# Rework of the score and output matmul layouts: padded shifted key weights, 64x64 output tiles, matching value selection, eviction and store patterns, and relocated engine alignment calls

A Trainium2 kernel in Tile, reviewed for correctness before it was run.

## The reference

~~~python
import numpy as np
def setup_inputs():
    batch, heads, seq, dim = (8, 12, 1024, 64)
    return {'Q': np.random.randn(batch, heads, seq, dim).astype(np.float32), 'K': np.random.randn(batch, heads, seq, dim).astype(np.float32), 'V': np.random.randn(batch, heads, seq, dim).astype(np.float32), 'stride': 64}
def reference(Q: np.ndarray, K: np.ndarray, V: np.ndarray, stride: int) -> np.ndarray:
    batch, heads, seq, dim = Q.shape
    scale = 1.0 / np.sqrt(dim)
    result = np.zeros_like(V)
    for i in range(seq):
        attend_positions = np.arange(0, seq, stride)
        q = Q[:, :, i:i + 1, :].copy()
        k = K[:, :, attend_positions, :].copy()
        v = V[:, :, attend_positions, :].copy()
        scores = np.einsum('bhqd,bhkd->bhqk', q, k) * scale
        weights = np.exp(scores - np.max(scores, axis=-1, keepdims=True))
        weights = weights / (np.sum(weights, axis=-1, keepdims=True) + 1e-10)
        result[:, :, i, :] = np.einsum('bhqk,bhkd->bhqd', weights, v)[:, :, 0, :]
    return result.astype(np.float32)
import numpy as _np_drawn
_drawn = setup_inputs
def setup_inputs():
    _np_drawn.random.seed(228257001)
    return _drawn()
~~~

## The kernel before

This version passed the check below.

~~~python
import dataclasses
import math
from contextlib import ExitStack
import concourse.bass as bass
import concourse.tile as tile
from concourse import bass_utils, mybir
from concourse._compat import with_exitstack
FP32 = mybir.dt.float32
BF16 = mybir.dt.bfloat16
I16 = mybir.dt.int16
I32 = mybir.dt.int32
AF = mybir.ActivationFunctionType
ALU = mybir.AluOpType
def _ap_with(ap: bass.AP, new_ap, extra_offset: int = 0) -> bass.AP:
    return dataclasses.replace(
        ap, ap=[list(p) for p in new_ap], offset=ap.offset + extra_offset
    )
def _copy(nc, out: bass.AP, in_: bass.AP):
    sides = [
        mybir.BassSymbolicTensorAccessPattern(
            ap=side.ap, dtype=side.dtype, bass_ap=side,
            is_dma=True, for_custom_bir_dma=True,
        )
        for side in (in_, out)
    ]
    return nc.sync.add_instruction(
        mybir.InstDMACopy(
            name=nc.get_next_instruction_name(), engine=mybir.EngineType.SP,
            ins=sides[:1], outs=sides[1:], queue="qSPDynamicHW",
            mode="Copy",
        )
    )
class Program:
    ENGINES = ("PE", "DVE", "ACT", "POOL", "SP")
    def __init__(self, nc, tc):
        self.nc, self.tc, self.ops = nc, tc, []
        self.writer, self.readers = {}, {}
    def op(self, engine, fn, reads=(), writes=(), after=(), lane=None, gate=None, gates=(), looped=False, late=False, last=False):
        i = len(self.ops)
        deps, own = set(after), set()
        for k in reads:
            deps.add(self.writer.get(k))
            own.add(self.writer.get(k))
        for k in writes:
            deps.update(self.readers.get(k, ()))
            deps.add(self.writer.get(k))
            own.add(self.writer.get(k))
        deps.discard(None)
        for k in reads:
            self.readers.setdefault(k, []).append(i)
        for k in writes:
            self.writer[k], self.readers[k] = i, []
        self.ops.append(dict(
            engine=engine, fn=fn, lane=lane or engine, deps=deps, own=own,
            gate=gate, gates=gates, last=last, late=late, looped=looped or engine == "PE",
        ))
        return i
    def plan(self):
        known = {e: {} for e in self.ENGINES}
        before = {e: {} for e in self.ENGINES}
        signals = set()
        carriers = {}
        for i, o in enumerate(self.ops):
            if o["gate"]:
                carriers.setdefault(o["gate"], []).append(i)
        def learn(e, d):
            for k, v in self.ops[d]["done"].items():
                known[e][k] = max(known[e].get(k, -1), v)
        for i, o in enumerate(self.ops):
            e, waits, gate_waits = o["engine"], [], list(o["gates"])
            for gate, n in o["gates"]:
                assert carriers[gate][n - 1] < i, (i, gate, n)
                learn(e, carriers[gate][n - 1])
            for d in sorted(o["deps"], reverse=True):
                p = self.ops[d]
                if p["lane"] == e and (e == "PE" or d not in o["own"]):
                    continue
                if known[e].get(p["lane"], -1) >= d:
                    continue
                assert not o["looped"], ("needs more gates", i, e, d, p["lane"])
                while d is not None and self.ops[d]["gate"]:
                    later = (j for j in range(d + 1, i) if self.ops[j]["lane"] == p["lane"])
                    d = next(later, None)
                if d is None:
                    d = self.ops.index(p)
                    gate_waits.append((p["gate"], carriers[p["gate"]].index(d) + 1))
                else:
                    waits.append(d)
                learn(e, d)
            o["waits"], o["gates"] = waits, gate_waits
            signals.update(waits)
            done = dict(known[e])
            if o["lane"] == e:
                for k, v in before[e].items():
                    done[k] = max(done.get(k, -1), v)
                before[e] = done
            done[o["lane"]] = i
            o["done"] = done
        counts = {}
        for i, o in enumerate(self.ops):
            transfer = o["lane"] != o["engine"]
            o["step"] = 16 if transfer else int(i in signals or o["looped"] or o["last"])
            if o["gate"]:
                assert not transfer and i not in signals, (i, o)
                o["step"] = 0
            assert o["step"] or o["gate"] or not o["looped"], (i, o)
            if o["step"]:
                counts[o["lane"]] = counts.get(o["lane"], 0) + o["step"]
            o["count"] = counts.get(o["lane"], 0)
        return counts, list(carriers)
    def put(self, o, sems, gates, less):
        engine = self.engines[o["engine"]]
        for gate, n in o["gates"]:
            engine.wait_ge(gates[gate], n - less.get(gate, 0))
        for d in o["waits"]:
            p = self.ops[d]
            engine.wait_ge(sems[p["lane"]], p["count"])
        r = o["fn"]()
        if o["gate"]:
            r.then_inc(gates[o["gate"]], 1)
        elif o["step"]:
            r.then_inc(sems[o["lane"]], o["step"])
    def rest(self, sems, gates, less):
        for o in self.ops:
            if o["late"]:
                self.put(o, sems, gates, less)
    def emit(self, loops):
        nc = self.nc
        engines = self.engines = {
            "PE": nc.tensor, "DVE": nc.vector, "ACT": nc.scalar,
            "POOL": nc.gpsimd, "SP": nc.sync,
        }
        counts, names = self.plan()
        sems = {lane: nc.alloc_semaphore(f"at_{lane}") for lane in counts}
        gates = {name: nc.alloc_semaphore(f"gate_{name}") for name in names}
        with self.tc.tile_critical(no_gpsimd_drain=True):
            for e, at in (("ACT", 0), ("DVE", 0), ("POOL", 120)):
                engines[e].addr_align(128, offset=at, max_nops=0)
            for o in self.ops:
                if not o["looped"] and not o["late"]:
                    self.put(o, sems, gates, {})
            nc.sync.wait_ge(sems["ACT"], counts["ACT"])
            for loop in loops:
                loop(sems, gates)
        stores = [(sems[lane], n) for lane, n in counts.items() if lane.startswith("out")]
        return stores, [*sems.values(), *gates.values()]
@with_exitstack
def kernel_body(
    ctx: ExitStack,
    tc: tile.TileContext,
    Q: bass.AP,
    K: bass.AP,
    V: bass.AP,
    stride: int,
    out: bass.AP,
):
    nc = tc.nc
    B, H, S, D = Q.shape
    NK = S // stride
    scale = 1.0 / math.sqrt(D)
    P = 128
    HG = 4
    NG = B * H // HG
    NH = B * H
    NC = NG // 2
    SD = S * D
    NB = 16
    TURN = 2
    FIRST, LAST, ROUNDS = 2, 22, 4
    AHEAD = 3
    EPS = 1e-10
    assert NH == NG * HG == 96 and S == 1024 and D == 64 and NK == 16
    sb = ctx.enter_context(tc.tile_pool(name="sb", bufs=1))
    ps = ctx.enter_context(tc.tile_pool(name="ps", bufs=1, space=bass.MemoryType.PSUM))
    edge = sb.tile([P, 32], FP32, name="edge")
    k_all = sb.tile([P, NG, 2, 4 * NK], BF16, name="k_all")
    identity = sb.tile([P, P], BF16, name="identity")
    perm_v = sb.tile([P, 2, 2, 4 * NK], BF16, name="perm_v")
    v_cur = sb.tile([P, 2, 4, D], BF16, name="v_cur")
    big = sb.tile([P, NB, 32 * D], FP32, name="big")
    qb = [sb.tile([P, 32 * D], BF16, name=f"qb{i}") for i in range(4)]
    qt = [sb.tile([P, 32 * D], BF16, name=f"qt{i}") for i in range(2)]
    s_t = [sb.tile([P, 32, NK], FP32, name=f"s_t{i}") for i in range(2)]
    ex = [sb.tile([P, 32, NK + 1], FP32, name=f"ex{i}") for i in range(2)]
    w_n = [sb.tile([P, 32, NK], BF16, name=f"w_n{i}") for i in range(2)]
    w_t = [sb.tile([P, 4, P], BF16, name=f"w_t{i}") for i in range(2)]
    top = [sb.tile([P, 32], FP32, name=f"top{i}") for i in range(2)]
    total = [sb.tile([P, 32], FP32, name=f"total{i}") for i in range(2)]
    rec = [sb.tile([P, 32], FP32, name=f"rec{i}") for i in range(2)]
    v_all = sb.tile([P, NG, 4, D], BF16, name="v_all")
    k_cur = sb.tile([P, 2, 2, 4 * NK], BF16, name="k_cur")
    s_sel = sb.tile([P, 4], FP32, name="s_sel")
    spare, later = big[:, NB - 1], big[:, NB - 2]
    k_raw = spare[:, 0 : NC * D].rearrange("p (n d) -> p n d", d=D)
    v_raw = spare[:, NC * D : 2 * NC * D].rearrange("p (n d) -> p n d", d=D)
    later_bf = later.bitcast(BF16)
    k_bf, k_r, v_bf, v_rep, v_rep2 = [
        later_bf[:, i * NC * D : (i + 1) * NC * D].rearrange("p (n d) -> p n d", d=D) for i in range(5)
    ]
    sc_ps = [ps.tile([P, 512], FP32, name=f"sc{i}") for i in range(2)]
    o_ps = [ps.tile([P, 2, 512], FP32, name=f"o{i}") for i in range(2)]
    prog = Program(nc, tc)
    op = prog.op
    def load(g):
        n, b = 32, g % NB
        over = {NB - 1: ["k_raw", "v_raw"], NB - 2: ["k_bf0", "k_bf1", "k_r", "v_bf", "v_rep0", "v_rep1"]}
        op("SP", lambda: _copy(
            nc, big[:, b], _ap_with(Q, [[HG * SD // n, n], [1, HG * SD // n]], g * HG * SD),
        ), writes=[f"b{b}a", f"b{b}b"] + (over.get(g) or []), lane=f"q{b}")
    def store(g, n):
        b = g % NB
        op("SP", lambda: send(g, n), lane=f"out{b}",
           reads=[f"b{i % NB}{h}" for i in range(g, g + n) for h in "ab"])
    def send(g, n):
        o = big[:, g % NB : g % NB + n]
        return _copy(
            nc,
            _ap_with(out, [[8 * D, P], [SD, HG * n], [1, 8 * D]], g * HG * SD),
            _ap_with(o, [o.ap[0], [1, 1], [1, 32 * n * D]]),
        )
    def first_loads():
        def rows(name, tile_, src, i0, n, lane):
            op("SP", lambda: nc.sync.dma_start(tile_[:, i0 : i0 + n], _ap_with(
                src, [[stride * D, P], [2 * HG * SD, n], [1, D]], 2 * HG * SD * i0,
            )), writes=[name], lane=lane)
        op("SP", lambda: nc.sync.dma_start(big[:, 0], _ap_with(Q, [[32 * D, P], [1, 32 * D]])),
           writes=["b0a", "b0b"], lane="q0")
        rows("k_raw", k_raw, K, 0, NC, "out6")
        load(1)
        rows("v_raw", v_raw, V, 0, NC, "out7")
        for g in range(2, NB - 2):
            load(g)
    def constants():
        op("POOL", lambda: nc.gpsimd.memset(identity, 0.0), writes=["identity"])
        op("POOL", lambda: nc.gpsimd.affine_select(
            out=identity, in_=identity, compare_op=ALU.not_equal, fill=1.0, base=0,
            pattern=[[-1, P]], channel_multiplier=1,
        ), reads=["identity"], writes=["identity"])
        for c in range(2):
            op("POOL", lambda c=c: nc.gpsimd.tensor_copy(
                out=perm_v[:, c],
                in_=_ap_with(identity, [identity.ap[0], [0, 2], [1, 4 * NK]], 64 * c),
            ), reads=["identity"], writes=[f"perm{c}"])
        op("DVE", lambda: nc.vector.memset(k_all, 0.0), writes=["k_zero"])
        for i in range(2):
            op("DVE", lambda i=i: nc.vector.memset(ex[i], EPS), writes=[f"ex{i}"])
        op("DVE", lambda: nc.vector.tensor_reduce(
            out=s_sel,
            in_=identity.rearrange("p (e s k) -> p s e k", e=2, s=4),
            op=ALU.max, axis=mybir.AxisListType.XY,
        ), reads=["identity"], writes=["s_sel"])
    def key_rows():
        op("ACT", lambda: nc.scalar.copy(k_bf[:, 0:6], k_raw[:, 0:6]), reads=["k_raw"], writes=["k_bf0"])
        op("POOL", lambda: nc.gpsimd.tensor_copy(out=k_bf[:, 6:], in_=k_raw[:, 6:]),
           reads=["k_raw"], writes=["k_bf1"])
        op("DVE", lambda: nc.vector.transpose(
            k_r.rearrange("p n d -> p (n d)").bitcast(I32), k_bf.rearrange("p n d -> p (n d)").bitcast(I32),
        ), reads=["k_bf0", "k_bf1"], writes=["k_r"])
    def keys(c, s, e):
        fn = nc.vector.tensor_copy if e == "DVE" else nc.scalar.copy
        src = 32 * (2 * c + s // 2)
        op(e, lambda: fn(
            k_all[32 * s : 32 * s + 32, c::2, :, NK * s : NK * s + NK],
            k_r[src : src + 32].rearrange("p n (a k f) -> p a n f k", a=2, f=2)[:, s % 2],
        ), reads=["k_r", "k_zero"], writes=[f"k{c}{s}"])
    def value_sums(n):
        for c in range(2):
            r = nc.tensor.matmul(
                o_ps[n][:, c, 0 : NC * D // 2],
                lhsT=perm_v[:, n].rearrange("p e k -> p (e k)"),
                rhs=v_bf[:, 6 * c : 6 * c + 6], start=True, stop=True,
            )
        return r
    def value_rows():
        op("POOL", lambda: nc.gpsimd.tensor_copy(out=v_bf, in_=v_raw), reads=["v_raw"],
           writes=["v_bf"], gate="stV")
        for n in range(2):
            op("PE", None, reads=["v_bf", f"perm{n}"],
               writes=[f"o{n}"], gates=[("stV", 1)])
    def value_copy(n):
        to = (v_rep, v_rep2)[n]
        op("ACT", lambda: nc.scalar.copy(
            to.rearrange("p (c n) d -> p c (n d)", c=2), o_ps[n][:, :, 0 : NC * D // 2],
        ), reads=[f"o{n}"], writes=[f"v_rep{n}"], gate="ev")
    def value_blocks(n, xs):
        rep = (v_rep, v_rep2)[n]
        for x in xs:
            if n == 0:
                op("DVE", lambda x=x: nc.vector.tensor_scalar(
                    out=v_all[:, n::2, x], in0=rep, scalar1=s_sel[:, x : x + 1], scalar2=None,
                    op0=ALU.mult,
                ), reads=[f"v_rep{n}", "s_sel"], writes=[f"v_all{n}{x}"])
            else:
                op("ACT", lambda x=x: nc.scalar.activation(
                    out=v_all[:, n::2, x], in_=rep, func=AF.Copy, bias=0.0, scale=s_sel[:, x : x + 1],
                ), reads=[f"v_rep{n}", "s_sel"], writes=[f"v_all{n}{x}"])
    half = 16 * D
    def cast_a(g):
        q, b = big[:, g % NB], qb[g % 4]
        op("ACT", lambda: nc.scalar.copy(b[:, half:], q[:, half:]),
           reads=[f"b{g % NB}{h}" for h in "ab"], writes=[f"qb{g % 4}1"])
    def cast_p(g):
        q, b = big[:, g % NB], qb[g % 4]
        op("POOL", lambda: nc.gpsimd.tensor_copy(out=b[:, 0:half], in_=q[:, 0:half]),
           reads=[f"b{g % NB}{h}" for h in "ab"] + [f"qb{g % 4}1"] * (g > FIRST), writes=[f"qb{g % 4}0"], gate="qp")
    def turn(g):
        return nc.vector.transpose(qt[g % 2].bitcast(I32), qb[g % 4].bitcast(I32))
    def turn_over(g, **how):
        op("DVE", lambda: turn(g), reads=[f"qb{g % 4}0", f"qb{g % 4}1"], writes=[f"qt{g % 2}"],
           gate="turned", gates=[("qp", g + 1)], **how)
    def place_k(g):
        n = 1 if g < 2 else 2
        op("POOL", lambda: nc.gpsimd.tensor_copy(
            out=k_cur[:, g % 2 : g % 2 + n].rearrange("p g f x -> p (g f x)").bitcast(I32),
            in_=k_all[:, g : g + n].rearrange("p g f x -> p (g f x)").bitcast(I32),
        ), reads=["k_zero"] + [f"k{i % 2}{s}" for i in range(g, g + n) for s in range(4)],
           writes=[f"k_cur{i % 2}" for i in range(g, g + n)], gate=None if g == 1 else "stK")
    def place_v(g):
        n = 1 if g < 2 else 2
        op("POOL", lambda: nc.gpsimd.tensor_copy(
            out=v_cur[:, g % 2 : g % 2 + n].rearrange("p g x d -> p (g x d)").bitcast(I32),
            in_=v_all[:, g : g + n].rearrange("p g x d -> p (g x d)").bitcast(I32),
        ), reads=[f"v_all{i % 2}{x}" for i in range(g, g + n) for x in range(4)],
           writes=[f"v_cur{i % 2}" for i in range(g, g + n)], gate=None if g == 1 else "stV")
    def scores(g):
        op("PE", None, reads=[f"qt{g % 2}", f"k_cur{g % 2}"], writes=[f"sc{g % 2}"],
           gates=[("turned", g + 1)] + [("stK", g // 2 + 1)] * (g % 2 == 0), gate="sc")
    def lay(g):
        return nc.vector.transpose(s_t[g % 2].rearrange("p n k -> p (n k)"), sc_ps[g % 2])
    def spread(g, **how):
        op("DVE", lambda: lay(g), reads=[f"sc{g % 2}"], writes=[f"s_t{g % 2}"],
           gate="own" if how.get("looped") else None, gates=[("sc", g + 1)], **how)
    def highest(g):
        return nc.vector.tensor_reduce(out=top[g % 2], in_=s_t[g % 2], op=ALU.max, axis=mybir.AxisListType.X)
    def maximum(g, **how):
        op("DVE", lambda: highest(g), reads=[f"s_t{g % 2}"], writes=[f"top{g % 2}"],
           gates=[("own", 2 * (g - FIRST) + 1)] if how.get("looped") else [], **how)
    def subtract(g):
        op("POOL", lambda: nc.gpsimd.tensor_tensor(
            out=s_t[g % 2], in0=s_t[g % 2],
            in1=top[g % 2].unsqueeze(2).to_broadcast([P, 32, NK]), op=ALU.subtract,
        ), reads=[f"s_t{g % 2}", f"top{g % 2}"], writes=[f"s_t{g % 2}"])
    def raise_(g):
        op("ACT", lambda: nc.scalar.activation(
            out=ex[g % 2][:, :, 0:NK], in_=s_t[g % 2], func=AF.Exp, bias=0.0, scale=scale,
        ), reads=[f"s_t{g % 2}"], writes=[f"ex{g % 2}"], gate="ex" if g < LAST - 1 else None)
    def sums(g):
        return nc.vector.tensor_reduce(out=total[g % 2], in_=ex[g % 2], op=ALU.add, axis=mybir.AxisListType.X)
    def add_up(g, **how):
        op("DVE", lambda: sums(g), reads=[f"ex{g % 2}"], writes=[f"total{g % 2}"],
           gate="own" if how.get("looped") else None, gates=[("ex", g + 1)] if g < LAST - 1 else [], **how)
    def inverse(g):
        return nc.vector.reciprocal(rec[g % 2], total[g % 2])
    def invert(g, **how):
        op("DVE", lambda: inverse(g), reads=[f"total{g % 2}"], writes=[f"rec{g % 2}"],
           gates=[("own", 2 * (g + 1 - FIRST) + 2)] if how.get("looped") else [], **how)
    def normalise(g):
        op("POOL", lambda: nc.gpsimd.tensor_tensor(
            out=_ap_with(w_n[g % 2], [w_n[g % 2].ap[0], [1, 2], [64, 8], [32, 2], [2, NK]]),
            in0=ex[g % 2][:, :, 0:NK].rearrange("p (x t u) k -> p x t u k", x=2, u=2),
            in1=rec[g % 2].rearrange("p (x t u) -> p x t u", x=2, u=2).unsqueeze(4).to_broadcast([P, 2, 8, 2, NK]),
            op=ALU.mult,
        ), reads=[f"ex{g % 2}", f"rec{g % 2}"], writes=[f"w_n{g % 2}"], gate="wn")
    def back(g):
        return nc.vector.transpose(
            w_t[g % 2].rearrange("p t m -> p (t m)").bitcast(I32),
            w_n[g % 2].rearrange("p n k -> p (n k)").bitcast(I32),
        )
    def weights_back(g, **how):
        op("DVE", lambda: back(g), reads=[f"w_n{g % 2}"], writes=[f"w_t{g % 2}"], gate="wt",
           gates=[("wn", g + 1)], **how)
    def outputs(g, h):
        op("PE", None, reads=[f"w_t{g % 2}", f"v_cur{g % 2}"], writes=[f"o{h}"],
           gates=[("ev", 2 * g + h + 1)] + [("wt", g + 1)] * (h == 0) + [("stV", g // 2 + 2)] * (h == g % 2 == 0))
    def evict(g, h):
        o = o_ps[h].rearrange("p e (t s d) -> p s t e d", t=2, d=D)
        to = big[:, g % NB].rearrange("p (s t e d) -> p s t e d", s=4, t=4, e=2)[:, :, 2 * h : 2 * h + 2]
        op("ACT", lambda: nc.scalar.copy(to, o), reads=[f"o{h}"], writes=[f"b{g % NB}{'ab'[h]}"],
           gate=None if g == NG - 1 or (g, h) == (NG - 3, 1) else "ev")
    first_loads()
    constants()
    key_rows()
    for s in range(4):
        keys(0, s, "DVE" if s < 2 else "ACT")
    place_k(0)
    cast_a(0)
    cast_p(0)
    for s in range(4):
        keys(1, s, "DVE")
    turn_over(0)
    value_rows()
    place_k(1)
    scores(0)
    value_copy(0)
    cast_a(1)
    cast_p(1)
    value_copy(1)
    cast_a(2)
    value_blocks(0, range(2))
    order = [("S", 0, 1), ("S", 1, 1)]
    for g in range(2, 10):
        order += [("S", g, 1), ("L", NB + g - 2, 1)]
    order += [("S", g, 2) for g in range(10, 22, 2)]
    def issue(done, flush=False):
        while order:
            kind, g, some = order[0]
            need = g + some - 1 if kind == "S" else g - NB + 1
            if not flush and need > done:
                return
            order.pop(0)
            if kind == "L":
                load(g)
            else:
                store(g, some)
    def on(f, g, *a, **how):
        if 0 <= g < NG:
            f(g, *a, **how)
    def next_keys(g):
        if g < NG:
            place_k(g)
        elif g < NG + AHEAD:
            op("POOL", lambda: nc.gpsimd.nop(), gate="stK")
    for n in range(NG + 4):
        how = dict(looped=FIRST <= n < LAST, late=n >= LAST)
        on(evict, n - 3, 1)
        if n - 3 == NG - 3:
            op("ACT", lambda: nc.scalar.nop(), reads=[f"b{(NG - 3) % NB}b"], gate="ev")
        if n < NG:
            spread(n, **how)
        if n == 0:
            maximum(n)
        on(turn_over, n + 1, **how)
        if n == 0:
            value_blocks(0, range(2, 4))
        elif n < NG:
            maximum(n, **how)
        on(add_up, n - 1, **how)
        on(weights_back, n - 2, **how)
        on(invert, n - 1, **how)
        if n == NG - 1:
            for g in range(AHEAD):
                op("DVE", lambda: nc.vector.nop(), gate="turned", late=True)
        if n % 2 and n > 1:
            next_keys(n + 1)
        on(cast_p, n + 2)
        if n % 2 == 0 and n > 2:
            on(place_v, n - 2)
        if n < NG:
            subtract(n)
        if n == 1:
            next_keys(n + 1)
        if n == 1 or n == 2:
            place_v(n - 1)
        on(normalise, n - 1)
        if n + 1 < NG + AHEAD:
            scores(n + 1)
        for h in range(2):
            on(outputs, n - 2, h)
        on(cast_a, n + 3)
        if n < NG:
            raise_(n)
        if n < 2:
            value_blocks(1, range(2 * n, 2 * n + 2))
        if n == 1:
            load(NB - 2)
            load(NB - 1)
        on(evict, n - 2, 0)
        issue(n - 3 if n + 3 < NG else n - 4)
    issue(NG, flush=True)
    def pe_stream(sems, gates):
        pe = nc.tensor
        def score_products(g):
            for f in range(2):
                for e in range(2):
                    r = pe.matmul(
                        sc_ps[g % 2][64 * e : 64 * e + 64], lhsT=k_cur[:, g % 2, f],
                        rhs=_ap_with(
                            qt[g % 2], [qt[g % 2].ap[0], [2 * D, 8], [2, 32], [16 * D, 2]],
                            extra_offset=D * e + f,
                        ),
                        start=f == 0, stop=f == 1, tile_position=(0, 64 * e),
                    )
            r.then_inc(gates["sc"], 1)
        def output_products(g, h):
            for t in range(2):
                for e in range(2):
                    rows = slice(64 * e, 64 * e + 64)
                    r = pe.matmul(
                        o_ps[h][:, e, 256 * t : 256 * t + 256], lhsT=w_t[g % 2][rows, 2 * h + t],
                        rhs=v_cur[rows, g % 2].rearrange("p s d -> p (s d)"),
                        start=True, stop=True, tile_position=(64 * e, 0),
                    )
            r.then_inc(sems["PE"], 1)
        pe.wait_ge(gates["stV"], 1)
        for n in range(2):
            value_sums(n).then_inc(sems["PE"], 1)
        for g in range(AHEAD):
            pe.wait_ge(gates["turned"], g + 1)
            if g % 2 == 0:
                pe.wait_ge(gates["stK"], g // 2 + 1)
            score_products(g)
        with pe.Fori(0, NG // TURN):
            for j in range(TURN):
                pe.wait_ge(gates["turned"], j + AHEAD + 1)
                if j:
                    pe.wait_ge(gates["stK"], (j + AHEAD) // 2 + 1)
                score_products(j + AHEAD)
                for h in range(2):
                    pe.wait_ge(gates["ev"], 2 * j + h + 1)
                    if h == 0:
                        pe.wait_ge(gates["wt"], j + 1)
                        if j == 0:
                            pe.wait_ge(gates["stV"], 2)
                    output_products(j, h)
            for name, n in (("turned", TURN), ("wt", TURN), ("ev", 2 * TURN), ("stK", 1), ("stV", 1)):
                pe.sem_inc(gates[name], -n)
    def dve_stream(sems, gates):
        dve = nc.vector
        with dve.Fori(0, (LAST - FIRST) // ROUNDS):
            for j in range(ROUNDS):
                g = FIRST + j
                dve.wait_ge(gates["sc"], g + 1)
                lay(g).then_inc(gates["own"], 1)
                dve.wait_ge(gates["qp"], g + 2)
                turn(g + 1).then_inc(gates["turned"], 1)
                dve.wait_ge(gates["own"], 2 * j + 1)
                highest(g).then_inc(sems["DVE"], 1)
                dve.wait_ge(gates["ex"], g)
                sums(g - 1).then_inc(gates["own"], 1)
                dve.wait_ge(gates["wn"], g - 1)
                back(g - 2).then_inc(gates["wt"], 1)
                dve.wait_ge(gates["own"], 2 * j + 2)
                inverse(g - 1).then_inc(sems["DVE"], 1)
            for name in ("sc", "qp", "ex", "wn"):
                dve.sem_inc(gates[name], -ROUNDS)
            dve.sem_inc(gates["own"], -2 * ROUNDS)
        prog.rest(sems, gates, {name: LAST - FIRST for name in ("sc", "qp", "ex", "wn")})
    pending, sems = prog.emit([dve_stream, pe_stream])
    with tc.tile_critical(sync_engine=mybir.EngineType.Pool, no_gpsimd_drain=True) as landed:
        for sem, n in pending:
            nc.gpsimd.wait_ge(sem, n)
        nc.clear_and_free_semaphores(sems)
    tc.no_sync_barrier()
    end = send(NG - 2, 2)
    tc.declare_no_dep(end.ins, landed, reason="waits for the older stores alone")
_INS = ['Q', 'K', 'V', 'stride']
_OUTS = [((8, 12, 1024, 64), 'float32')]
_NUMBERS = {'stride': 64}
def kernel(**inputs):
    import numpy as _np
    import concourse.bacc as _bacc
    import concourse.tile as _tile
    from concourse import mybir as _mybir
    from concourse.bass_utils import run_bass_kernel_spmd as _run
    nc = _bacc.Bacc("TRN2", target_bir_lowering=False, num_devices=1)
    arrays, args = {}, []
    for name in _INS:
        if name in _NUMBERS:
            args.append(_NUMBERS[name])
            continue
        a = _np.ascontiguousarray(inputs[name])
        if a.dtype.kind in "iu":
            a = a.astype(_np.int64)
        arrays[f"in_{name}_dram"] = a
        args.append(nc.dram_tensor(f"in_{name}_dram", a.shape, _mybir.dt.from_np(a.dtype), kind="ExternalInput").ap())
    for i, (shape, dtype) in enumerate(_OUTS):
        dt = _mybir.dt.from_np(_np.dtype(dtype))
        args.append(nc.dram_tensor(f"out_{i}_dram", shape, dt, kind="ExternalOutput").ap())
    with _tile.TileContext(nc) as tc:
        kernel_body(tc, *args)
    r = _run(nc, [arrays], core_ids=[0])
    got = tuple(r.results[0][f"out_{i}_dram"] for i in range(len(_OUTS)))
    return got[0]
~~~

## The change

The change moves strided sequence permutations out of the matmul and store paths. Keys sit in a 160-column buffer with zero gaps, so two shifted 128-column windows let four full-array matmuls accumulate one score bank. Output products become pairs of diagonal 64x64 tiles whose result partitions already follow output order, giving 4 KiB DRAM store runs instead of 2 KiB. Key, value, normalise, selector and evict patterns follow the new index order, and the instruction alignment requests of ACT and DVE move to the start of the kernel.

~~~diff
--- before.py
+++ after.py
@@ -133,10 +133,8 @@
         counts, names = self.plan()
         sems = {lane: nc.alloc_semaphore(f"at_{lane}") for lane in counts}
         gates = {name: nc.alloc_semaphore(f"gate_{name}") for name in names}
         with self.tc.tile_critical(no_gpsimd_drain=True):
-            for e, at in (("ACT", 0), ("DVE", 0), ("POOL", 120)):
-                engines[e].addr_align(128, offset=at, max_nops=0)
             for o in self.ops:
                 if not o["looped"] and not o["late"]:
                     self.put(o, sems, gates, {})
             nc.sync.wait_ge(sems["ACT"], counts["ACT"])
@@ -154,8 +152,10 @@
     stride: int,
     out: bass.AP,
 ):
     nc = tc.nc
+    for engine in (nc.scalar, nc.vector):
+        engine.addr_align(128, max_nops=0)
     B, H, S, D = Q.shape
     NK = S // stride
     scale = 1.0 / math.sqrt(D)
     P = 128
@@ -172,24 +172,24 @@
     assert NH == NG * HG == 96 and S == 1024 and D == 64 and NK == 16
     sb = ctx.enter_context(tc.tile_pool(name="sb", bufs=1))
     ps = ctx.enter_context(tc.tile_pool(name="ps", bufs=1, space=bass.MemoryType.PSUM))
     edge = sb.tile([P, 32], FP32, name="edge")
-    k_all = sb.tile([P, NG, 2, 4 * NK], BF16, name="k_all")
+    k_all = sb.tile([P, NG, 2, 2, 32], BF16, name="k_all")
     identity = sb.tile([P, P], BF16, name="identity")
-    perm_v = sb.tile([P, 2, 2, 4 * NK], BF16, name="perm_v")
+    perm_v = sb.tile([P, 2, 2, 2, 2, NK], BF16, name="perm_v")
     v_cur = sb.tile([P, 2, 4, D], BF16, name="v_cur")
     big = sb.tile([P, NB, 32 * D], FP32, name="big")
     qb = [sb.tile([P, 32 * D], BF16, name=f"qb{i}") for i in range(4)]
     qt = [sb.tile([P, 32 * D], BF16, name=f"qt{i}") for i in range(2)]
     s_t = [sb.tile([P, 32, NK], FP32, name=f"s_t{i}") for i in range(2)]
     ex = [sb.tile([P, 32, NK + 1], FP32, name=f"ex{i}") for i in range(2)]
     w_n = [sb.tile([P, 32, NK], BF16, name=f"w_n{i}") for i in range(2)]
-    w_t = [sb.tile([P, 4, P], BF16, name=f"w_t{i}") for i in range(2)]
+    w_t = [sb.tile([P, 8, 64], BF16, name=f"w_t{i}") for i in range(2)]
     top = [sb.tile([P, 32], FP32, name=f"top{i}") for i in range(2)]
     total = [sb.tile([P, 32], FP32, name=f"total{i}") for i in range(2)]
     rec = [sb.tile([P, 32], FP32, name=f"rec{i}") for i in range(2)]
     v_all = sb.tile([P, NG, 4, D], BF16, name="v_all")
-    k_cur = sb.tile([P, 2, 2, 4 * NK], BF16, name="k_cur")
+    k_cur = sb.tile([P, 2, 2, 5 * 32], BF16, name="k_cur")
     s_sel = sb.tile([P, 4], FP32, name="s_sel")
     spare, later = big[:, NB - 1], big[:, NB - 2]
     k_raw = spare[:, 0 : NC * D].rearrange("p (n d) -> p n d", d=D)
     v_raw = spare[:, NC * D : 2 * NC * D].rearrange("p (n d) -> p n d", d=D)
@@ -214,9 +214,9 @@
     def send(g, n):
         o = big[:, g % NB : g % NB + n]
         return _copy(
             nc,
-            _ap_with(out, [[8 * D, P], [SD, HG * n], [1, 8 * D]], g * HG * SD),
+            _ap_with(out, [[16 * D, P], [2 * SD, 2 * n], [1, 16 * D]], g * HG * SD),
             _ap_with(o, [o.ap[0], [1, 1], [1, 32 * n * D]]),
         )
     def first_loads():
         def rows(name, tile_, src, i0, n, lane):
@@ -238,16 +238,17 @@
         ), reads=["identity"], writes=["identity"])
         for c in range(2):
             op("POOL", lambda c=c: nc.gpsimd.tensor_copy(
                 out=perm_v[:, c],
-                in_=_ap_with(identity, [identity.ap[0], [0, 2], [1, 4 * NK]], 64 * c),
+                in_=_ap_with(identity, [identity.ap[0], [16, 2], [0, 2], [32, 2], [1, NK]], 64 * c),
             ), reads=["identity"], writes=[f"perm{c}"])
         op("DVE", lambda: nc.vector.memset(k_all, 0.0), writes=["k_zero"])
         for i in range(2):
             op("DVE", lambda i=i: nc.vector.memset(ex[i], EPS), writes=[f"ex{i}"])
+        op("DVE", lambda: nc.vector.memset(k_cur, 0.0), writes=["k_cur0", "k_cur1"])
         op("DVE", lambda: nc.vector.tensor_reduce(
             out=s_sel,
-            in_=identity.rearrange("p (e s k) -> p s e k", e=2, s=4),
+            in_=identity.rearrange("p (b e u k) -> p u e b k", b=2, e=2, u=2),
             op=ALU.max, axis=mybir.AxisListType.XY,
         ), reads=["identity"], writes=["s_sel"])
     def key_rows():
         op("ACT", lambda: nc.scalar.copy(k_bf[:, 0:6], k_raw[:, 0:6]), reads=["k_raw"], writes=["k_bf0"])
@@ -257,18 +258,18 @@
             k_r.rearrange("p n d -> p (n d)").bitcast(I32), k_bf.rearrange("p n d -> p (n d)").bitcast(I32),
         ), reads=["k_bf0", "k_bf1"], writes=["k_r"])
     def keys(c, s, e):
         fn = nc.vector.tensor_copy if e == "DVE" else nc.scalar.copy
-        src = 32 * (2 * c + s // 2)
+        src, b, u = 32 * (2 * c + s // 2), s % 2, s // 2
         op(e, lambda: fn(
-            k_all[32 * s : 32 * s + 32, c::2, :, NK * s : NK * s + NK],
-            k_r[src : src + 32].rearrange("p n (a k f) -> p a n f k", a=2, f=2)[:, s % 2],
+            k_all[32 * s : 32 * s + 32, c::2, :, b, NK * u : NK * u + NK],
+            k_r[src : src + 32].rearrange("p n (a k f) -> p a n f k", a=2, f=2)[:, b],
         ), reads=["k_r", "k_zero"], writes=[f"k{c}{s}"])
     def value_sums(n):
         for c in range(2):
             r = nc.tensor.matmul(
                 o_ps[n][:, c, 0 : NC * D // 2],
-                lhsT=perm_v[:, n].rearrange("p e k -> p (e k)"),
+                lhsT=perm_v[:, n].rearrange("p b e u k -> p (b e u k)"),
                 rhs=v_bf[:, 6 * c : 6 * c + 6], start=True, stop=True,
             )
         return r
     def value_rows():
@@ -309,11 +310,12 @@
         op("DVE", lambda: turn(g), reads=[f"qb{g % 4}0", f"qb{g % 4}1"], writes=[f"qt{g % 2}"],
            gate="turned", gates=[("qp", g + 1)], **how)
     def place_k(g):
         n = 1 if g < 2 else 2
+        gap = k_cur[:, 0, 0, 32:].bitcast(I32)
         op("POOL", lambda: nc.gpsimd.tensor_copy(
-            out=k_cur[:, g % 2 : g % 2 + n].rearrange("p g f x -> p (g f x)").bitcast(I32),
-            in_=k_all[:, g : g + n].rearrange("p g f x -> p (g f x)").bitcast(I32),
+            out=_ap_with(gap, [gap.ap[0], [80, 2 * n], [32, 2], [1, 16]], 160 * (g % 2)),
+            in_=k_all[:, g : g + n].rearrange("p g f b x -> p (g f) b x").bitcast(I32),
         ), reads=["k_zero"] + [f"k{i % 2}{s}" for i in range(g, g + n) for s in range(4)],
            writes=[f"k_cur{i % 2}" for i in range(g, g + n)], gate=None if g == 1 else "stK")
     def place_v(g):
         n = 1 if g < 2 else 2
@@ -355,11 +357,11 @@
         op("DVE", lambda: inverse(g), reads=[f"total{g % 2}"], writes=[f"rec{g % 2}"],
            gates=[("own", 2 * (g + 1 - FIRST) + 2)] if how.get("looped") else [], **how)
     def normalise(g):
         op("POOL", lambda: nc.gpsimd.tensor_tensor(
-            out=_ap_with(w_n[g % 2], [w_n[g % 2].ap[0], [1, 2], [64, 8], [32, 2], [2, NK]]),
-            in0=ex[g % 2][:, :, 0:NK].rearrange("p (x t u) k -> p x t u k", x=2, u=2),
-            in1=rec[g % 2].rearrange("p (x t u) -> p x t u", x=2, u=2).unsqueeze(4).to_broadcast([P, 2, 8, 2, NK]),
+            out=_ap_with(w_n[g % 2], [w_n[g % 2].ap[0], [64, 8], [1, 2], [32, 2], [2, NK]]),
+            in0=ex[g % 2][:, :, 0:NK].rearrange("p (t x u) k -> p t x u k", x=2, u=2),
+            in1=rec[g % 2].rearrange("p (t x u) -> p t x u", x=2, u=2).unsqueeze(4).to_broadcast([P, 8, 2, 2, NK]),
             op=ALU.mult,
         ), reads=[f"ex{g % 2}", f"rec{g % 2}"], writes=[f"w_n{g % 2}"], gate="wn")
     def back(g):
         return nc.vector.transpose(
@@ -372,10 +374,10 @@
     def outputs(g, h):
         op("PE", None, reads=[f"w_t{g % 2}", f"v_cur{g % 2}"], writes=[f"o{h}"],
            gates=[("ev", 2 * g + h + 1)] + [("wt", g + 1)] * (h == 0) + [("stV", g // 2 + 2)] * (h == g % 2 == 0))
     def evict(g, h):
-        o = o_ps[h].rearrange("p e (t s d) -> p s t e d", t=2, d=D)
-        to = big[:, g % NB].rearrange("p (s t e d) -> p s t e d", s=4, t=4, e=2)[:, :, 2 * h : 2 * h + 2]
+        o = o_ps[h].rearrange("p c (t x d) -> p x (c t) d", t=2, d=D)
+        to = big[:, g % NB].rearrange("p (x t d) -> p x t d", x=4, t=8)[:, :, 4 * h : 4 * h + 4]
         op("ACT", lambda: nc.scalar.copy(to, o), reads=[f"o{h}"], writes=[f"b{g % NB}{'ab'[h]}"],
            gate=None if g == NG - 1 or (g, h) == (NG - 3, 1) else "ev")
     first_loads()
     constants()
@@ -469,27 +471,28 @@
     issue(NG, flush=True)
     def pe_stream(sems, gates):
         pe = nc.tensor
         def score_products(g):
-            for f in range(2):
-                for e in range(2):
+            for e in range(2):
+                for f in range(2):
                     r = pe.matmul(
-                        sc_ps[g % 2][64 * e : 64 * e + 64], lhsT=k_cur[:, g % 2, f],
+                        sc_ps[g % 2], lhsT=k_cur[:, g % 2, f, 32 * (1 - e) : 32 * (1 - e) + P],
                         rhs=_ap_with(
-                            qt[g % 2], [qt[g % 2].ap[0], [2 * D, 8], [2, 32], [16 * D, 2]],
-                            extra_offset=D * e + f,
+                            qt[g % 2], [qt[g % 2].ap[0], [D, 8], [16 * D, 2], [2, 32]],
+                            extra_offset=8 * D * e + f,
                         ),
-                        start=f == 0, stop=f == 1, tile_position=(0, 64 * e),
+                        start=e + f == 0, stop=e + f == 2,
                     )
             r.then_inc(gates["sc"], 1)
         def output_products(g, h):
-            for t in range(2):
-                for e in range(2):
-                    rows = slice(64 * e, 64 * e + 64)
+            for t in range(4):
+                for b in range(2):
+                    rows = slice(64 * b, 64 * b + 64)
                     r = pe.matmul(
-                        o_ps[h][:, e, 256 * t : 256 * t + 256], lhsT=w_t[g % 2][rows, 2 * h + t],
-                        rhs=v_cur[rows, g % 2].rearrange("p s d -> p (s d)"),
-                        start=True, stop=True, tile_position=(64 * e, 0),
+                        o_ps[h][rows, t // 2, 256 * (t % 2) : 256 * (t % 2) + 256],
+                        lhsT=w_t[g % 2][rows, 4 * h + t],
+                        rhs=v_cur[rows, g % 2].rearrange("p x d -> p (x d)"),
+                        start=True, stop=True, tile_position=(64 * b, 64 * b),
                     )
             r.then_inc(sems["PE"], 1)
         pe.wait_ge(gates["stV"], 1)
         for n in range(2):
~~~

## The check

The check is the build for the chip, then a run in the instruction-level simulator with its race detector on. The run must end, and the outputs must be finite and agree with the reference within bounds. The ways it can end:

A. it passes
B. a data race: two accesses to the same memory (SBUF, PSUM or DRAM) that nothing orders, a PSUM bank conflict among them
C. a semaphore race: a wait that different increments can meet, or an increment or clear that is not ordered with a wait and can change what the wait sees
D. deadlock or hang: instructions wait on each other for ever, whether the build finds the cycle, the simulator stops, or the run times out
E. NaN or inf turns up in an output or on the way
F. wrong values: finite, but they differ from the reference by more than the check allows
G. a read of memory that was never written or still holds another tile's data, or an access out of bounds
H. the build refuses the kernel: no space, an operand or instruction that the hardware rules do not allow, or a check of the builder such as low-precision accumulation
I. the chip stops the program with an error

## The review, before the run

**Score layout.** `keys` puts head s at b = s%2, u = s//2. `place_k` works in int32 units: base 16, slot step 160, f step 80, b step 32. This fills bf16 columns 32..63 and 96..127 of each 160. The largest index is 16+240+32+15 = 303, below the row's 320.

The window for e=0 starts at 32 and the window for e=1 at 0. Score row 64b+32e+16u+k therefore receives only its own e, and the other window adds zeros. The rhs covers n = 16b'+8e+a and reaches at most element 2047. The column is 64a+32b'+pp.

**Weights and outputs.** After `lay`, partition 64b+32e+pp and slot 4a+2b'+u hold head 2u+b, row 32pp+16b'+8e+a. `normalise` writes 64a+b'+32u+2k, at most 511. `back` gives `w_t[64b+32e+16u+k, a, 2pp+b']`.

`perm_v` selects raw row 64c+32u+16b+k. `s_sel` orders x as 2u+e, so `v_cur` is nonzero exactly where its row has that u and e.

`evict` lands at x*512+64a = u*1024+(8e+a)*64. `send` uses 16D per partition, which gives 1024b+32pp+16b' rows, and 2*SD per u. Every index agrees with head and row. The stored region covers four whole heads per group without overlap.

**PSUM.** The score group has one start (`e + f == 0`) and one stop, over the same 128x512 region, so all bits are set before the three additions. Each output matmul is a complete group. A later start in the same bank clears bits, not data, as before.

The two diagonal tiles write one bank together, but on partitions 0..63 and 64..127. The Trainium skill page "PSUM — Partial Sum Buffer" reports measured collisions per bank and 32-partition quadrant, so these are disjoint. Six of eight banks are used.

**Gaps in `k_cur`.** The DVE memset writes both names, `writes=["k_cur0", "k_cur1"]`. `place_k(0)` waits for a later DVE key copy, which covers the memset in DVE order. PE is then held by `stK`. For slot 1, POOL order followed by `qp` and `turned` covers it, as in the old version. No gap column is read unwritten.

**Semaphores.** No gated op was added, and no wait or loop decrement changed. Twelve PE trips still take 2 from `turned` and `wt`, 4 from `ev`, 1 each from `stK` and `stV`. The five DVE trips are untouched. Each product function still increments once, on its last matmul.

**Reuse.** `w_t` halves by h and `big` halves by h cover the same bytes as before. The `ev`, `wt` and `stV` guards therefore protect the same regions. SBUF stays near 190 KB per partition; `k_cur` grows by only 768 bytes.

**Builder acceptance.** Several forms are new.
- `normalise` has four free dimensions that no longer merge jointly across operands. Separately they do: the output becomes [64,8],[1,2],[2,32], and the inputs become two dimensions each.
- `s_sel` reduces [P,2,2,2,16] over XY into a flat [P,4]. The element counts match, but the shapes differ.
- `perm_v` copies with four free dimensions. The old `evict` already used an unmergeable four-dimensional source, though on ACT.
- The (c t) merge in `evict` has strides 512 and 256 with t=2, so it is legal.
- The source bitcast in `place_k` is now on a four-dimensional pattern with even strides.
- `addr_align` now stands outside the critical section; it carries no data.

The place deserving least trust is the `normalise` operand pattern, if an instruction with three tensors is limited to three free dimensions and the builder merges dimensions jointly.

**Numerics.** The bf16 operands and fp32 accumulation are unchanged. The added products are zero times finite, initialised queries.

Chances: A 0.80, B 0.04, C 0.01, D 0.01, E 0.01, F 0.03, G 0.01, H 0.08, I 0.01.

Forecast: A.

## The result

The version passed the check. It also gave the right result on a Trainium2 chip.

## An earlier try

An earlier version of this change failed with a data race:

~~~text
RaceCondition: Serialization hazard (Pool instruction with Q7 core 0 reading SBUF partitions 64-79 then Pool instruction with Q7 core 4 reading SBUF partitions 64-79): the earlier instruction is Pool instruction #22 and engine Pool is only synchronized with Pool instructions through #21 when the current instruction issues; two Q7 cores both reading, or both writing, the same 16 SBUF partitions at the same time can corrupt data and hang the Pool engine (seen on trn2 hardware). Make the Pool engine wait for the earlier instruction's completion before it issues the current one.
Earlier instruction:
I-210 :  PL TensorCopy wait:S[at_POOL]>=6 out=[dt.int32@v_cur_65_set+32896:[[512, 64], [1, 128]]] in=[dt.int32@v_all_87_set+196608:[[3072, 64], [1, 128]]]  update:S[gate_stV]++1
Current instruction:
I-212 :  PL TensorTensor wait:S[at_DVE]>=9 out=[dt.bfloat16@w_n0_77_set:[[512, 128], [1, 2], [2, 256]]] in=[dt.float32@ex0_75_set:[[544, 128], [17, 32], [1, 16]], dt.float32@rec0_85_set:[[32, 128], [1, 32], [0, 16]]] op=AluOpType.mult  update:S[gate_wn]++1
~~~

From that version to this one:

~~~diff
--- before.py
+++ after.py
@@ -134,8 +134,6 @@
         sems = {lane: nc.alloc_semaphore(f"at_{lane}") for lane in counts}
         gates = {name: nc.alloc_semaphore(f"gate_{name}") for name in names}
         with self.tc.tile_critical(no_gpsimd_drain=True):
-            for e, at in (("ACT", 0), ("DVE", 0), ("POOL", 120)):
-                engines[e].addr_align(128, offset=at, max_nops=0)
             for o in self.ops:
                 if not o["looped"] and not o["late"]:
                     self.put(o, sems, gates, {})
@@ -155,6 +153,8 @@
     out: bass.AP,
 ):
     nc = tc.nc
+    for engine in (nc.scalar, nc.vector):
+        engine.addr_align(128, max_nops=0)
     B, H, S, D = Q.shape
     NK = S // stride
     scale = 1.0 / math.sqrt(D)
@@ -173,22 +173,22 @@
     sb = ctx.enter_context(tc.tile_pool(name="sb", bufs=1))
     ps = ctx.enter_context(tc.tile_pool(name="ps", bufs=1, space=bass.MemoryType.PSUM))
     edge = sb.tile([P, 32], FP32, name="edge")
-    k_all = sb.tile([P, NG, 2, 4 * NK], BF16, name="k_all")
+    k_all = sb.tile([P, NG, 2, 2, 32], BF16, name="k_all")
     identity = sb.tile([P, P], BF16, name="identity")
-    perm_v = sb.tile([P, 2, 2, 4 * NK], BF16, name="perm_v")
-    v_cur = sb.tile([P, 2, 2, 4, D], BF16, name="v_cur")
+    perm_v = sb.tile([P, 2, 2, 2, 2, NK], BF16, name="perm_v")
+    v_cur = sb.tile([P, 2, 4, D], BF16, name="v_cur")
     big = sb.tile([P, NB, 32 * D], FP32, name="big")
     qb = [sb.tile([P, 32 * D], BF16, name=f"qb{i}") for i in range(4)]
     qt = [sb.tile([P, 32 * D], BF16, name=f"qt{i}") for i in range(2)]
     s_t = [sb.tile([P, 32, NK], FP32, name=f"s_t{i}") for i in range(2)]
     ex = [sb.tile([P, 32, NK + 1], FP32, name=f"ex{i}") for i in range(2)]
     w_n = [sb.tile([P, 32, NK], BF16, name=f"w_n{i}") for i in range(2)]
-    w_t = [sb.tile([P, 4, P], BF16, name=f"w_t{i}") for i in range(2)]
+    w_t = [sb.tile([P, 8, 64], BF16, name=f"w_t{i}") for i in range(2)]
     top = [sb.tile([P, 32], FP32, name=f"top{i}") for i in range(2)]
     total = [sb.tile([P, 32], FP32, name=f"total{i}") for i in range(2)]
     rec = [sb.tile([P, 32], FP32, name=f"rec{i}") for i in range(2)]
     v_all = sb.tile([P, NG, 4, D], BF16, name="v_all")
-    k_cur = sb.tile([P, 2, 2, 4 * NK], BF16, name="k_cur")
+    k_cur = sb.tile([P, 2, 2, 5 * 32], BF16, name="k_cur")
     s_sel = sb.tile([P, 4], FP32, name="s_sel")
     spare, later = big[:, NB - 1], big[:, NB - 2]
     k_raw = spare[:, 0 : NC * D].rearrange("p (n d) -> p n d", d=D)
@@ -215,7 +215,7 @@
         o = big[:, g % NB : g % NB + n]
         return _copy(
             nc,
-            _ap_with(out, [[8 * D, P], [SD, HG * n], [1, 8 * D]], g * HG * SD),
+            _ap_with(out, [[16 * D, P], [2 * SD, 2 * n], [1, 16 * D]], g * HG * SD),
             _ap_with(o, [o.ap[0], [1, 1], [1, 32 * n * D]]),
         )
     def first_loads():
@@ -239,15 +239,15 @@
         for c in range(2):
             op("POOL", lambda c=c: nc.gpsimd.tensor_copy(
                 out=perm_v[:, c],
-                in_=_ap_with(identity, [identity.ap[0], [0, 2], [1, 4 * NK]], 64 * c),
+                in_=_ap_with(identity, [identity.ap[0], [16, 2], [0, 2], [32, 2], [1, NK]], 64 * c),
             ), reads=["identity"], writes=[f"perm{c}"])
         op("DVE", lambda: nc.vector.memset(k_all, 0.0), writes=["k_zero"])
-        op("DVE", lambda: nc.vector.memset(v_cur, 0.0), writes=["v_cur0", "v_cur1"])
         for i in range(2):
             op("DVE", lambda i=i: nc.vector.memset(ex[i], EPS), writes=[f"ex{i}"])
+        op("DVE", lambda: nc.vector.memset(k_cur, 0.0), writes=["k_cur0", "k_cur1"])
         op("DVE", lambda: nc.vector.tensor_reduce(
             out=s_sel,
-            in_=identity.rearrange("p (e s k) -> p s e k", e=2, s=4),
+            in_=identity.rearrange("p (b e u k) -> p u e b k", b=2, e=2, u=2),
             op=ALU.max, axis=mybir.AxisListType.XY,
         ), reads=["identity"], writes=["s_sel"])
     def key_rows():
@@ -259,16 +259,16 @@
         ), reads=["k_bf0", "k_bf1"], writes=["k_r"])
     def keys(c, s, e):
         fn = nc.vector.tensor_copy if e == "DVE" else nc.scalar.copy
-        src = 32 * (2 * c + s // 2)
+        src, b, u = 32 * (2 * c + s // 2), s % 2, s // 2
         op(e, lambda: fn(
-            k_all[32 * s : 32 * s + 32, c::2, :, NK * s : NK * s + NK],
-            k_r[src : src + 32].rearrange("p n (a k f) -> p a n f k", a=2, f=2)[:, s % 2],
+            k_all[32 * s : 32 * s + 32, c::2, :, b, NK * u : NK * u + NK],
+            k_r[src : src + 32].rearrange("p n (a k f) -> p a n f k", a=2, f=2)[:, b],
         ), reads=["k_r", "k_zero"], writes=[f"k{c}{s}"])
     def value_sums(n):
         for c in range(2):
             r = nc.tensor.matmul(
                 o_ps[n][:, c, 0 : NC * D // 2],
-                lhsT=perm_v[:, n].rearrange("p e k -> p (e k)"),
+                lhsT=perm_v[:, n].rearrange("p b e u k -> p (b e u k)"),
                 rhs=v_bf[:, 6 * c : 6 * c + 6], start=True, stop=True,
             )
         return r
@@ -311,20 +311,19 @@
            gate="turned", gates=[("qp", g + 1)], **how)
     def place_k(g):
         n = 1 if g < 2 else 2
+        gap = k_cur[:, 0, 0, 32:].bitcast(I32)
         op("POOL", lambda: nc.gpsimd.tensor_copy(
-            out=k_cur[:, g % 2 : g % 2 + n].rearrange("p g f x -> p (g f x)").bitcast(I32),
-            in_=k_all[:, g : g + n].rearrange("p g f x -> p (g f x)").bitcast(I32),
+            out=_ap_with(gap, [gap.ap[0], [80, 2 * n], [32, 2], [1, 16]], 160 * (g % 2)),
+            in_=k_all[:, g : g + n].rearrange("p g f b x -> p (g f) b x").bitcast(I32),
         ), reads=["k_zero"] + [f"k{i % 2}{s}" for i in range(g, g + n) for s in range(4)],
            writes=[f"k_cur{i % 2}" for i in range(g, g + n)], gate=None if g == 1 else "stK")
     def place_v(g):
         n = 1 if g < 2 else 2
-        for e in range(2):
-            rows = slice(64 * e, 64 * e + 64)
-            op("POOL", lambda rows=rows, e=e: nc.gpsimd.tensor_copy(
-                out=v_cur[rows, g % 2 : g % 2 + n, e].rearrange("p g s d -> p g (s d)").bitcast(I32),
-                in_=v_all[rows, g : g + n].rearrange("p g s d -> p g (s d)").bitcast(I32),
-            ), reads=[f"v_all{i % 2}{x}" for i in range(g, g + n) for x in range(4)],
-               writes=[f"v_cur{i % 2}" for i in range(g, g + n)], gate=None if g == 1 or e == 0 else "stV")
+        op("POOL", lambda: nc.gpsimd.tensor_copy(
+            out=v_cur[:, g % 2 : g % 2 + n].rearrange("p g x d -> p (g x d)").bitcast(I32),
+            in_=v_all[:, g : g + n].rearrange("p g x d -> p (g x d)").bitcast(I32),
+        ), reads=[f"v_all{i % 2}{x}" for i in range(g, g + n) for x in range(4)],
+           writes=[f"v_cur{i % 2}" for i in range(g, g + n)], gate=None if g == 1 else "stV")
     def scores(g):
         op("PE", None, reads=[f"qt{g % 2}", f"k_cur{g % 2}"], writes=[f"sc{g % 2}"],
            gates=[("turned", g + 1)] + [("stK", g // 2 + 1)] * (g % 2 == 0), gate="sc")
@@ -359,9 +358,9 @@
            gates=[("own", 2 * (g + 1 - FIRST) + 2)] if how.get("looped") else [], **how)
     def normalise(g):
         op("POOL", lambda: nc.gpsimd.tensor_tensor(
-            out=_ap_with(w_n[g % 2], [w_n[g % 2].ap[0], [1, 2], [64, 8], [32, 2], [2, NK]]),
-            in0=ex[g % 2][:, :, 0:NK].rearrange("p (x t u) k -> p x t u k", x=2, u=2),
-            in1=rec[g % 2].rearrange("p (x t u) -> p x t u", x=2, u=2).unsqueeze(4).to_broadcast([P, 2, 8, 2, NK]),
+            out=_ap_with(w_n[g % 2], [w_n[g % 2].ap[0], [64, 8], [1, 2], [32, 2], [2, NK]]),
+            in0=ex[g % 2][:, :, 0:NK].rearrange("p (t x u) k -> p t x u k", x=2, u=2),
+            in1=rec[g % 2].rearrange("p (t x u) -> p t x u", x=2, u=2).unsqueeze(4).to_broadcast([P, 8, 2, 2, NK]),
             op=ALU.mult,
         ), reads=[f"ex{g % 2}", f"rec{g % 2}"], writes=[f"w_n{g % 2}"], gate="wn")
     def back(g):
@@ -376,8 +375,8 @@
         op("PE", None, reads=[f"w_t{g % 2}", f"v_cur{g % 2}"], writes=[f"o{h}"],
            gates=[("ev", 2 * g + h + 1)] + [("wt", g + 1)] * (h == 0) + [("stV", g // 2 + 2)] * (h == g % 2 == 0))
     def evict(g, h):
-        o = o_ps[h].rearrange("p t (e s d) -> p s (t e) d", e=2, d=D)
-        to = big[:, g % NB].rearrange("p (s t d) -> p s t d", s=4, t=8)[:, :, 4 * h : 4 * h + 4]
+        o = o_ps[h].rearrange("p c (t x d) -> p x (c t) d", t=2, d=D)
+        to = big[:, g % NB].rearrange("p (x t d) -> p x t d", x=4, t=8)[:, :, 4 * h : 4 * h + 4]
         op("ACT", lambda: nc.scalar.copy(to, o), reads=[f"o{h}"], writes=[f"b{g % NB}{'ab'[h]}"],
            gate=None if g == NG - 1 or (g, h) == (NG - 3, 1) else "ev")
     first_loads()
@@ -473,23 +472,27 @@
     def pe_stream(sems, gates):
         pe = nc.tensor
         def score_products(g):
-            for f in range(2):
-                for e in range(2):
+            for e in range(2):
+                for f in range(2):
                     r = pe.matmul(
-                        sc_ps[g % 2][64 * e : 64 * e + 64], lhsT=k_cur[:, g % 2, f],
+                        sc_ps[g % 2], lhsT=k_cur[:, g % 2, f, 32 * (1 - e) : 32 * (1 - e) + P],
                         rhs=_ap_with(
-                            qt[g % 2], [qt[g % 2].ap[0], [2 * D, 8], [2, 32], [16 * D, 2]],
-                            extra_offset=D * e + f,
+                            qt[g % 2], [qt[g % 2].ap[0], [D, 8], [16 * D, 2], [2, 32]],
+                            extra_offset=8 * D * e + f,
                         ),
-                        start=f == 0, stop=f == 1, tile_position=(0, 64 * e),
+                        start=e + f == 0, stop=e + f == 2,
                     )
             r.then_inc(gates["sc"], 1)
         def output_products(g, h):
-            for t in range(2):
-                r = pe.matmul(
-                    o_ps[h][:, t], lhsT=w_t[g % 2][:, 2 * h + t],
-                    rhs=v_cur[:, g % 2].rearrange("p e s d -> p (e s d)"), start=True, stop=True,
-                )
+            for t in range(4):
+                for b in range(2):
+                    rows = slice(64 * b, 64 * b + 64)
+                    r = pe.matmul(
+                        o_ps[h][rows, t // 2, 256 * (t % 2) : 256 * (t % 2) + 256],
+                        lhsT=w_t[g % 2][rows, 4 * h + t],
+                        rhs=v_cur[rows, g % 2].rearrange("p x d -> p (x d)"),
+                        start=True, stop=True, tile_position=(64 * b, 64 * b),
+                    )
             r.then_inc(sems["PE"], 1)
         pe.wait_ge(gates["stV"], 1)
         for n in range(2):
~~~

## Which parts matter

Each of these was run through the same check:

- the change without its part at lines 137 to 158 (from `for e, at in (("ACT", 0), ("DVE", 0), ("POOL", 120)):`) of the kernel before: passed the check
- the change without its part at lines 247 to 270 (from `op("DVE", lambda: nc.vector.tensor_reduce(`) of the kernel before: was refused by the build ("IndexError: slice (Some(0), Some(16), None) for dimension 3 is out of range [0, 2] for [128, 24, 2, 2, 32] /   line 540, in kernel_body: pending, sems = prog.emit([dve_stream, pe_stream]) /   line 139, in emit: self.put(o, sems, gates, {})")
- the change without its part at lines 376 to 491 (from `o = o_ps[h].rearrange("p e (t s d) -> p s t e d", t=2, d=D)`) of the kernel before: was refused by the build ("AssertionError: matmul output partition dimension mismatch: expected 160 (lhsT free dimension), but got 64 /   line 540, in kernel_body: pending, sems = prog.emit([dve_stream, pe_stream]) /   line 142, in emit: loop(sems, gates)")

## Why

**Pool copies and the Q7 cores.** The earlier try decides this point. Its `place_v` issued two Pool copies over `rows = slice(64 * e, 64 * e + 64)`. The report's `gate_stV` update, even slot and single group identify group 0's copy for e=1.

That copy starts at partition 64, and the checker has Q7 core 0 reading partitions 64-79. The next Pool instruction spans 128 partitions, so core 4 reads the same 64-79, and nothing made Pool wait for that copy first.

In the passing version `place_v` is one copy over `v_cur[:, ...]` and `v_all[:, ...]`. The new `place_k` takes its partitions from `gap.ap[0]`, again all 128. Every other Pool instruction with data also spans 128 partitions, so each block of 16 keeps its core. The kernel before had the whole copy already. The earlier try differs elsewhere too, including its score layout, but the message names this copy.

**Zero gaps in `k_cur`.** `place_k` writes bf16 columns 32-63 and 96-127 of each 160. The windows start at `32 * (1 - e)` and span 128 columns, so they also read 0-31, 64-95 and 128-159. Only the memset with `writes=["k_cur0", "k_cur1"]` fills those.

`place_k(0)` waits for `k01`, a DVE copy issued after the memset, and PE waits for `stK`. For slot 1, `place_k(1)` waits for later DVE key copies and precedes the `qp` increment for group 1, which leads to `turned`. Without the memset the gaps would be read unwritten (not run).

**Score accumulation.** Four matmuls write the same 128x512 region, with `start=e + f == 0` on the first alone. With `start=f == 0` and `stop=f == 1` both kept inside the new loop, the e=1 start would overwrite the e=0 rows with products of the zero gaps, giving finite wrong scores (not run).

**Two output tiles in one bank.** `o_ps[h][rows, ...]` with `tile_position=(64 * b, 64 * b)` puts the pair on partitions 0-63 and 64-127. The Trainium skill page "PSUM — Partial Sum Buffer" measures start-flag clearing and collisions between two engines per bank and 32-partition quadrant, which supports taking the halves as independent. For two TensorE row tiles it reports collisions within one bank and quadrant, and it also quotes a vendor guide that different row tiles cannot access the same bank at the same time. It reports no measurement of two row tiles in different quadrants of one bank, so here the passing run and the chip result are the evidence. Two row tiles writing the same partitions of that bank would not be (not run).

**The index chain.** Score row 64b+32e+16u+k holds head 2u+b, in the order used by `keys`, `perm_v` and `s_sel`. `evict` writes column x*512+64a with x = 2u+e. `send` places partition 64b+2pp+b' at 1024 elements each and steps `2 * SD` for u. This yields head 2u+b and row 32pp+16b'+8e+a, which is where Q was loaded. Exchanging u and e in `s_sel` alone would select the wrong value blocks (not run).

**The `normalise` patterns.** The earlier try's message prints its output as `[1, 2], [2, 256]` beside inputs `[17, 32], [1, 16]`. Operands are thus merged separately. By that rule the new output is [64,8],[1,2],[2,32], three free dimensions.

**Parts left out.** With the old `addr_align` calls the kernel also passed, so the move is not needed to pass the check. Keeping the old `keys` block was refused with an `IndexError` on the reshaped `k_all`. Keeping the old products was refused because `k_cur` is now 160 columns wide. These two show that the parts belong together by shape, and say nothing of values or order.

**Not settled.** No run disturbed the memset, the start flag, the tile positions or the value order singly. Those explanations rest on counting, supported by the pass of the whole. Whether the earlier try had further faults behind its first is not shown.

## On a chip

This version also gave the right result on a Trainium2 chip, so that run left no visible gap between simulator and silicon. What stays open is timing: one correct run does not cover every overlap of the paired output tiles in one bank, a case (two row tiles, different quadrants) that is not among the measurements reported on the skill page "PSUM — Partial Sum Buffer". The Pool hazard of the earlier try rests on the tool message, which says it was seen on trn2 hardware.

## The review in hindsight

The forecast was right. The deciding steps were the index chain from `keys` through `send`, carried in one set of letters until "Every index agrees with head and row", and the bank check, "on partitions 0..63 and 64..127". The gap columns were closed by a real ordering, the memset before a later DVE key copy.

There is one real omission. The review never asked which partitions each Pool instruction spans, although `place_k` was rewritten and `place_v` feeds the new 64-row products. That is where the earlier try raced. The lines `v_cur[:, g % 2 : g % 2 + n]` and `gap.ap[0]` would have closed it together with the other Pool operands: all cover 128 partitions. The 0.04 for a race was given without that check.

The place of least trust, `normalise`, was a fair builder doubt. "Separately they do" was the right arithmetic, but whether the builder merges separately was not visible in the code. The tool text printed later shows that it does.

## What to carry to other kernels

When several matmuls accumulate into one region, check that the first starts the group and that no later start flag falls in that bank and quadrant before the last. For tiles that may write one bank at the same time, check both their quadrants and their row tiles. When a layout changes, carry one set of index letters from load to store through every tile, since the two layout parts left out here were caught by a shape refusal, and a shape check does not see a wrong order of indices.
